# A change to a kernel

A Trainium2 kernel in raw Bass for eight cores. Each change is traced through the code before it is run; then its result is given, and at the end why.

## The inputs

From the reference program:

~~~python
D_MODEL = 1024
BATCH = 8
SEQ = 2048
DEPTH = 1
DEC_BATCH = 128
DEC_SEQ = 1
PAST_LEN = 16384
D_MIX = 2 * D_MODEL
SSD_WIDTH = (3 * D_MIX) // 4
SSD_HEAD_DIM = 64
SSD_HEADS = SSD_WIDTH // SSD_HEAD_DIM
SSD_GROUPS = 4
SSD_HEADS_PER_GROUP = SSD_HEADS // SSD_GROUPS
SSD_STATE = 64
SSD_CONV_W = 4
SSD_CHUNK = 128
CONV_DIM = SSD_WIDTH + 2 * SSD_GROUPS * SSD_STATE
POOL_WIDTH = D_MIX - SSD_WIDTH
POOL_WINDOWS = (2, 4, 8, 16)
POOL_GROUPS = len(POOL_WINDOWS)
POOL_GROUP_DIM = POOL_WIDTH // POOL_GROUPS
POOL_MAX = max(POOL_WINDOWS)
D_FF = 128 * ((8 * D_MODEL // 3 + 127) // 128)
FFN_CONV_W = 3
IN_COLS = SSD_WIDTH + CONV_DIM + SSD_HEADS + POOL_WIDTH
EPS = 1e-6
def setup_inputs(seed: int = 0) -> dict:
    key = jax.random.key(seed)
    ks = jax.random.split(key, 24)
    f32 = jnp.float32
    L = DEPTH
    def nrm(k, shape, scale):
        return jax.random.normal(k, shape, f32) * scale
    dt0 = jnp.exp(jax.random.uniform(ks[10], (L, SSD_HEADS), f32, math.log(1e-3), math.log(1e-1)))
    return {
        "x_prompt": nrm(ks[0], (BATCH, SEQ, D_MODEL), 1.0),
        "x_sample": nrm(ks[1], (DEC_BATCH, DEC_SEQ, D_MODEL), 1.0),
        "state_ssm": nrm(ks[2], (L, DEC_BATCH, SSD_HEADS, SSD_HEAD_DIM, SSD_STATE), 0.1),
        "state_conv": nrm(ks[3], (L, DEC_BATCH, SSD_CONV_W - 1, CONV_DIM), 1.0),
        "state_pool": nrm(ks[4], (L, DEC_BATCH, POOL_MAX - 1, POOL_WIDTH), 1.0),
        "state_ffn_conv": nrm(ks[5], (L, DEC_BATCH, FFN_CONV_W - 1, 2 * D_FF), 1.0),
        "norm1_w": 1.0 + nrm(ks[6], (L, D_MODEL), 0.02),
        "w_in": nrm(ks[7], (L, D_MODEL, IN_COLS), D_MODEL ** -0.5),
        "conv_w": nrm(ks[8], (L, SSD_CONV_W, CONV_DIM), SSD_CONV_W ** -0.5),
        "conv_b": nrm(ks[9], (L, CONV_DIM), 0.02),
        "dt_bias": dt0 + jnp.log(-jnp.expm1(-dt0)),
        "a_log": jnp.log(jax.random.uniform(ks[11], (L, SSD_HEADS), f32, 1.0, 16.0)),
        "d_skip": 1.0 + nrm(ks[12], (L, SSD_HEADS), 0.1),
        "ssd_norm_w": 1.0 + nrm(ks[13], (L, SSD_WIDTH), 0.02),
        "pool_w": nrm(ks[14], (L, POOL_GROUPS, POOL_GROUP_DIM, POOL_GROUP_DIM), POOL_GROUP_DIM ** -0.5),
        "pool_scale": 1.0 + nrm(ks[15], (L, POOL_WIDTH), 0.1),
        "w_out": nrm(ks[16], (L, D_MIX, D_MODEL), D_MIX ** -0.5),
        "norm2_w": 1.0 + nrm(ks[17], (L, D_MODEL), 0.02),
        "w_up": nrm(ks[18], (L, D_MODEL, 2 * D_FF), D_MODEL ** -0.5),
        "ffn_conv_w": nrm(ks[19], (L, FFN_CONV_W, 2 * D_FF), FFN_CONV_W ** -0.5),
        "ffn_conv_b": nrm(ks[20], (L, 2 * D_FF), 0.02),
        "w_down": nrm(ks[21], (L, D_FF, D_MODEL), D_FF ** -0.5),
        "final_norm_w": 1.0 + nrm(ks[22], (D_MODEL,), 0.02),
    }
~~~

## The kernel

This version passes the check below. Parts that the changes do not touch are left out, as marked.

~~~python
import contextlib
import numpy as np
import concourse.bass as bass
import concourse.mybir as mybir
from concourse.bass_utils import run_bass_kernel_spmd
F32 = mybir.dt.float32
BF16 = mybir.dt.bfloat16
AF = mybir.ActivationFunctionType
ALU = mybir.AluOpType
AX = mybir.AxisListType
NCORES = 8
D = 1024
SEQ = 2048
# ... lines 14 to 22 left out
INC = 4120
# ... lines 24 to 35 left out
    def did(self, *event):
        self.count += self.step
        self.table[event] = self.count
        return self.sem, self.step
    def after(self, *event):
        return self.sem, self.table.get(event, 1)
# ... lines 42 to 45 left out
def build_pass(table):
# ... lines 47 to 49 left out
    EI, EO = "ExternalInput", "ExternalOutput"
    x_p = dram("x_p", [SEQ, D], EI)
    x_s = dram("x_s", [NS, D], EI)
# ... lines 53 to 56 left out
    norm1_w = dram("norm1_w", [D // 128, 128], EI)
    w_in = dram("w_in", [D, INC], EI)
# ... lines 59 to 66 left out
    w_out = dram("w_out", [2 * D, D], EI)
    norm2_w = dram("norm2_w", [D // 128, 128], EI)
    w_up = dram("w_up", [D, 2 * DFF], EI)
    ffn_conv_w = dram("ffn_conv_w", [3 * 44, 128], EI)
    ffn_conv_b = dram("ffn_conv_b", [44, 128], EI)
    w_down = dram("w_down", [DFF, D], EI)
    final_norm_w = dram("final_norm_w", [1, D], EI)
    y_p = dram("y_p", [SEQ, D], EO)
    y_s = dram("y_s", [NS, D], EO)
# ... lines 76 to 83 left out
    x2s = dram("x2s", [SEQ + NS, D], "Internal")
# ... lines 85 to 94 left out
    def sb(stack, name, shape, dt=F32):
        return stack.enter_context(nc.sbuf_tensor(name, list(shape), dt))
# ... lines 97 to 103 left out
    vecA = sb(st, "vecA", [128, 112])
# ... lines 105 to 123 left out
    const_dve = signal("const_dve")
# ... lines 125 to 131 left out
    w_out_in = signal("w_out_in", 16)
    smp_pe = signal("smp_pe")
    smp_act = signal("smp_act")
    smp_dve = signal("smp_dve")
# ... lines 136 to 150 left out
    end_act = signal("end_act")
# ... lines 152 to 184 left out
    xin_ld = signal("xin_ld", 16)
# ... lines 186 to 217 left out
    ws = st.enter_context(contextlib.ExitStack())
    WA = sb(st, "WA", [128, 8 * INC + 16 * D], BF16)
# ... lines 220 to 224 left out
    up_block = {cc: b for b, (lo, hi) in enumerate(UPB) for cc in range(lo, hi)}
# ... lines 226 to 241 left out
    w_x_sb = WA[:, 0:8 * XW].rearrange("p (k c) -> p k c", k=8)
    w_z_sb = WA[:, 8 * XW:8 * INC].rearrange("p (k c) -> p k c", k=8)
    w_out_sb = WA[:, 8 * INC:8 * INC + 16 * D].rearrange("p (k c) -> p k c", k=16)
    pw16 = sb(ws, "pw16", [128, 4, 128], BF16)
    junk = sb(ws, "junk", [128, D], BF16)
    ssq = sb(ws, "ssq", [128, 8])
    ssq4 = sb(ws, "ssq4", [128, 4])
    Hs4 = sb(ws, "Hs4", [128, 4, 256])
    Hs = [Hs4[:, i, :].rearrange("p (a n) -> p a n", a=4) for i in range(2)]
    Tb = Hs4[:, 2, :].rearrange("p (a n) -> p a n", a=4)
    Pb = Hs4[:, 3, :].rearrange("p (a n) -> p a n", a=4)
    dtx_r = sb(ws, "dtx_r", [128, 3, P])
    y_r = sb(ws, "y_r", [128, 3, P])
    dec_r = sb(ws, "dec_r", [128, 3])
    B_r = sb(ws, "B_r", [128, NST])
# ... lines 257 to 262 stand in the diff
    hnTs = sb(sst, "hnTs", [128, 8, NS], BF16)
    dt_s = sb(sst, "dt_s", [NS, H])
    zs = sb(sst, "zs", [NS, SSDW])
    Rs = sb(sst, "Rs", [128, 16, NS])
    stc_tok = sb(sst, "stc_tok", [48, CONVD])
    stcT = sb(sst, "stcT", [128, 16, NS, 3])
    accs = sb(sst, "accs", [128, 16, NS])
    tmps = sb(sst, "tmps", [128, 16, NS])
    xa_s = sb(sst, "xa_s", [128, 16, NS])
    xbc_tok = sb(sst, "xbc_tok", [NS, CONVD])
    raw_tok = sb(sst, "raw_tok", [NS, CONVD])
    vTs = sb(sst, "vTs", [128, 4, NS])
    v_tok = sb(sst, "v_tok", [NS, POOLW])
    stp_tok = [sb(sst, f"stp_tok{i}", [120, POOLW]) for i in range(2)]
    stpT = sb(sst, "stpT", [128, 4, NS, 15])
# ... lines 278 to 288 left out
    vec_pieces = [
        (vecA[:, 0:112], [(norm1_w, 8), (norm2_w, 8), (conv_w, 64), (conv_b, 16), (ssd_norm_w, 12), (pool_scale, 4)]),
        (vecB[:, 0:88], [(ffn_conv_w[0:88, :], 88)]),
        (vecB[:, 88:176], [(ffn_conv_w[88:132, :], 44), (ffn_conv_b, 44)]),
    ]
    with nc.Block() as block:
        @block.sync
        def _(e):
            stp_flat = st_pool.rearrange("b j c -> (b j) c")
            for i, (dst, pieces) in enumerate(vec_pieces):
                if i:
                    e.wait_ge(*vec_tr.after(i - 1))
                r0 = 0
                for src, n in pieces:
                    e.dma_start(out=stage_v[r0:r0 + n, :], in_=src).then_inc(*vec_in[i].did(r0))
# ... lines 304 to 309 stand in the diff
                    e.dma_start(out=stc_tok[:], in_=st_conv.rearrange("b k c -> (b k) c")).then_inc(*stc_ld.did())
                    for q in range(2):
                        e.dma_start(out=stp_tok[q][:], in_=stp_flat[q * 120:(q + 1) * 120, :]).then_inc(*stp_ld.did(q))
            e.wait_ge(*smp_act.after("tok_raw", 3))
            e.dma_start(out=conv_s[:, 2, :], in_=raw_tok[:]).then_inc(*smp_out.did("conv"))
            e.wait_ge(*smp_act.after("v_tok"))
            e.dma_start(out=pool_s[:, 14, :], in_=v_tok[:]).then_inc(*smp_out.did("pool"))
            e.wait_ge(*smp_dve.after("dtx"))
            e.dma_start(out=scr_dtx, in_=dtx_s[:]).then_inc(*spread_st.did("dtx"))
            e.wait_ge(*smp_act.after("dec"))
            e.dma_start(out=scr_dec, in_=dec_s).then_inc(*spread_st.did("dec"))
            for rep in range(2):
                e.dma_start(out=scr_B[:, rep::2, :],
                            in_=xbc_tok[:, 1536:1792].rearrange("p (g n) -> p g n", g=4)).then_inc(*spread_st.did("B", rep))
                e.dma_start(out=scr_C[:, rep::2, :],
# ... lines 325 to 339 left out
        def _(e):
# ... lines 341 to 345 left out
            e.wait_ge(*const_made.after("tri1"))
            e.affine_select(tri[:], tri[:], [[1, 128]], ALU.is_ge, 0.0,
                            base=0, channel_multiplier=-1).then_inc(*const_made.did("tri"))
            e.memset(ones[:], 1.0).then_inc(*const_made.did("ones"))
            e.memset(negtri[:], NEGBIG).then_inc(*const_made.did("negtri1"))
            e.wait_ge(*const_made.after("negtri1"))
            e.affine_select(negtri[:], negtri[:], [[-1, 128]], ALU.is_gt, 0.0,
                            base=0, channel_multiplier=1).then_inc(*const_made.did("negtri"))
            e.iota(invc[:], [[1, 16]], base=1, channel_multiplier=0,
                   allow_small_or_imprecise_dtypes=True).then_inc(*const_made.did("invc"))
            for kc in range(8):
                e.dma_start(out=w_x_sb[:, kc, :],
                            in_=w_in[kc * 128:(kc + 1) * 128, SSDW:INC]).then_inc(*w_xbc_in.did(kc))
            for g in range(4):
                e.dma_start(out=pw16[:, g, :], in_=pool_w[g]).then_inc(*w_pool_in.did(g))
# ... lines 361 to 369 stand in the diff
                e.activation(col, col, AF.Ln, scale=1.0 / n, bias=eps_t[0:rows, :]).then_inc(*smp_act.did(ev, "ln"))
                e.wait_ge(*smp_act.after(ev, "ln"))
                e.activation(col, col, AF.Exp, scale=-0.5).then_inc(*smp_act.did(ev, "rstd"))
            e.wait_ge(*bc_in.total())
            e.activation(a_bc[:], a_bc[:], AF.Exp).then_inc(*const_act.did("a"))
            e.wait_ge(*xs_in_ld.after("norm"))
            e.activation(junk[0:NS, :], xs_in[:], AF.Square, accum_out=ssq[0:NS, 2:3]).then_inc(*smp_act.did("sq"))
            e.wait_ge(*const_dve.after("eps"))
            e.wait_ge(*smp_act.after("sq"))
            rstd(ssq[0:NS, 2:3], D, NS, "norm")
            e.wait_ge(*smp_act.after("norm", "rstd"))
            e.activation(xs_in[:], xs_in[:], AF.Copy, scale=ssq[0:NS, 2:3]).then_inc(*smp_act.did("xn"))
            e.wait_ge(*smp_dve.after("dt_bias"))
            e.activation(dt_s[:], dt_s[:], AF.Exp).then_inc(*smp_act.did("dt_exp"))
            e.wait_ge(*smp_act.after("dt_exp"))
# ... lines 385 to 389 left out
            for which, dst in (("tok_raw", raw_tok), ("tok_xbc", xbc_tok)):
                for q in range(4):
                    e.wait_ge(*smp_pe.after(which, q))
                    e.activation(dst[:, q * 512:(q + 1) * 512], ps[0:NS, q % 2, :],
# ... lines 394 to 398 left out
            e.activation(v_tok[:], ps[0:NS, 2, :], AF.Copy).then_inc(*smp_act.did("v_tok"))
            e.dma_start(out=pool_s[:, 0:14, :], in_=st_pool[:, 1:15, :]).then_inc(*old_st.did("pool"))
            for g in range(4):
                e.wait_ge(*smp_pe.after("pool", g))
                e.activation(ycatTs[:, 12 + g, :], ps[:, 7, 64 + g * NS:64 + (g + 1) * NS], AF.Copy,
                             scale=pscale[:, g:g + 1]).then_inc(*smp_act.did("pool", g))
            e.wait_ge(*smp_dve.after("dtA"))
            e.activation(dec_s, dtA_s, AF.Exp).then_inc(*smp_act.did("dec"))
            e.wait_ge(*smp_pe.after("z", 2))
            e.activation(zs[:], ps[0:NS, 3:6, :].rearrange("p a b -> p (a b)"), AF.Silu).then_inc(*smp_act.did("zs"))
        @block.vector
        def _(e):
            e.wait_ge(*const_made.after("tri"))
            e.tensor_copy(identb[:], ident[:]).then_inc(*const_dve.did("identb"))
            e.tensor_copy(tri16[:], tri[:]).then_inc(*const_dve.did("tri16"))
# ... lines 414 to 432 stand in the diff
                              ps[:, half, 0:384].rearrange("p (c x) -> p c x", c=8)).then_inc(*smp_dve.did("stcT", half))
            cw3 = vecA[:, 16:80].rearrange("p (k c) -> p k c", k=4)
# ... lines 435 to 440 stand in the diff
                            ALU.add).then_inc(*smp_dve.did("acc_b"))
            for k in range(3):
                e.wait_ge(*(smp_dve.after("acc", k - 1) if k else smp_dve.after("acc_b")))
                e.tensor_tensor(tmps[:], stcT[:, :, :, k], bcw(k), ALU.mult).then_inc(*smp_dve.did("tap", k))
# ... lines 445 to 450 stand in the diff
                              ps[:, c % 2, 0:240]).then_inc(*smp_dve.did("stpT", c))
            e.wait_ge(*smp_act.after("vTs"))
            for g in range(4):
                w = 2 << g
                e.wait_ge(*(smp_dve.after("mTs", g - 1) if g else smp_dve.after("stpT", 3)))
                e.tensor_reduce(wsum[:], stpT[:, g, :, 15 - (w - 1):15], AX.X, ALU.add).then_inc(*smp_dve.did("wred", g))
                e.wait_ge(*smp_dve.after("wred", g))
                e.tensor_tensor(wsum[:], wsum[:], vTs[:, g, :], ALU.add).then_inc(*smp_dve.did("wsum", g))
                e.wait_ge(*smp_dve.after("wsum", g))
                e.scalar_tensor_tensor(mTs[:, g, :], wsum[:], 1.0 / w, vTs[:, g, :],
                                       ALU.mult, ALU.subtract).then_inc(*smp_dve.did("mTs", g))
            e.wait_ge(*smp_act.after("dt"))
            e.tensor_tensor(dtA_s, dt_s[:], a_bc[0:NS, :], ALU.mult).then_inc(*smp_dve.did("dtA"))
            e.wait_ge(*smp_act.after("tok_xbc", 3))
            e.tensor_tensor(dtx_s[:].rearrange("p (h d) -> p h d", h=H),
                            xbc_tok[:, 0:SSDW].rearrange("p (h d) -> p h d", h=H),
                            bc(dt_s[:].unsqueeze(2), [NS, H, P]), ALU.mult).then_inc(*smp_dve.did("dtx"))
            e.tensor_tensor(xD_s[:].rearrange("p (h d) -> p h d", h=H),
                            xbc_tok[:, 0:SSDW].rearrange("p (h d) -> p h d", h=H),
                            bc(D_bc[0:NS, :].unsqueeze(2), [NS, H, P]), ALU.mult).then_inc(*smp_dve.did("xD"))
            e.wait_ge(*spread_ld.total())
            e.tensor_tensor(bc_r[:], B_r[:], C_r[:], ALU.mult).then_inc(*smp_dve.did("bc"))
            e.wait_ge(*smp_dve.after("bc"))
            e.tensor_reduce(cb_r[:], bc_r[:], AX.X, ALU.add).then_inc(*smp_dve.did("cb_r"))
# ... lines 475 to 486 stand in the diff
                    kc = half * 4 + q
                    t = e.transpose(ps[:, half, q * NS:(q + 1) * NS], xs_in[:, kc * 128:(kc + 1) * 128], ident[0:NS, 0:NS])
                t.then_inc(*smp_pe.did("hn_tr", half))
            e.wait_ge(*smp_dve.after("hn", 1))
            e.wait_ge(*w_xbc_in.total())
            for kc in range(8):
                m = e.matmul(ps[0:NS, 2, 0:H], hnTs[:, kc, :], w_x_sb[:, kc, 2048:2072], start=kc == 0, stop=kc == 7)
            m.then_inc(*smp_pe.did("dt"))
            for c in range(16):
                col = c * 128
                for kc in range(8):
# ... lines 498 to 503 stand in the diff
                    t = e.transpose(ps[:, half, q * 48:(q + 1) * 48],
                                    stc_tok[0:48, (half * 8 + q) * 128:(half * 8 + q + 1) * 128], ident[0:48, 0:48])
                t.then_inc(*smp_pe.did("stc_tr", half))
            e.wait_ge(*smp_dve.after("stcT", 1))
            e.wait_ge(*smp_act.after("Rs"))
            for which, src in (("tok_raw", Rs), ("tok_xbc", xa_s)):
                if which == "tok_xbc":
                    e.wait_ge(*smp_act.after("xa"))
                for q4 in range(4):
                    if (which, q4) not in (("tok_raw", 0), ("tok_raw", 1)):
                        e.wait_ge(*smp_act.after("tok_raw" if which == "tok_raw" or q4 < 2 else "tok_xbc", (q4 - 2) % 4))
# ... lines 515 to 520 stand in the diff
                for kc in range(8):
                    m = e.matmul(ps[:, 7, c * NS:(c + 1) * NS], w_x_sb[:, kc, col:col + 128], hnTs[:, kc, :],
                                 start=kc == 0, stop=kc == 7)
            m.then_inc(*smp_pe.did("v"))
            e.wait_ge(*smp_act.after("vTs"))
            for q in range(4):
                t = e.transpose(ps[0:NS, 2, q * 128:(q + 1) * 128], vTs[:, q, :], ident[:])
            t.then_inc(*smp_pe.did("v_tr"))
            e.wait_ge(*stp_ld.total())
            e.wait_ge(*smp_act.after("tok_xbc", 3))
            for c in range(4):
                if c >= 2:
                    e.wait_ge(*smp_dve.after("stpT", c - 2))
                for i in range(2):
                    t = e.transpose(ps[:, c % 2, i * 120:(i + 1) * 120], stp_tok[i][0:120, c * 128:(c + 1) * 128],
                                    ident[0:120, 0:120])
                t.then_inc(*smp_pe.did("stp_tr", c))
            e.wait_ge(*w_pool_in.total())
            for g in range(4):
                e.wait_ge(*smp_dve.after("mTs", g))
                if g:
                    e.wait_ge(*smp_act.after("pool", g - 1))
                e.matmul(ps[:, 7, 64 + g * NS:64 + (g + 1) * NS], pw16[:, g, :], mTs[:, g, :]).then_inc(*smp_pe.did("pool", g))
            e.wait_ge(*w_z_in.total())
            for g3 in range(3):
                for kc in range(8):
                    m = e.matmul(ps[0:NS, 3 + g3, :], hnTs[:, kc, :], w_z_sb[:, kc, g3 * 512:(g3 + 1) * 512],
                                 start=kc == 0, stop=kc == 7)
                m.then_inc(*smp_pe.did("z", g3))
# ... lines 550 to 556 stand in the diff
    Cz = [sb(pst, f"Cz{i}", [128, 4, T1], BF16) for i in range(2)]
    hnT = [hnA[:, i] for i in range(2)]
    Rst = [sb(pst, f"Rst{i}", [128, 3 + T1]) for i in range(4)]
    Acc6 = sb(pst, "Acc6", [128, 6 * T1])
    Acc = [Acc6[:, i * T1:(i + 1) * T1] for i in range(6)]
    xc = [sb(pst, f"xc{i}", [128, 4, T1], BF16) for i in range(2)]
    halo = sb(pst, "halo", [128, 16, 3])
    BT16 = sb(pst, "BT16", [128, 2, T1], BF16)
    V = sb(pst, "V", [128, 4, 15 + T1])
    SA = [sb(pst, f"SA{g}", [128, 15 + T1]) for g in range(2)]
    SB = sb(pst, "SB", [128, 15 + T1])
    mT16 = sb(pst, "mT16", [128, 4, T1], BF16)
    dt_tok = [sb(pst, f"dt_tok{i}", [128, 2 * H]) for i in range(2)]
    lndt = [sb(pst, f"lndt{i}", [128, 2 * H]) for i in range(2)]
    sm = [sb(pst, f"sm{i}", [128, 3, 2 * H]) for i in range(2)]
    nacum = [sb(pst, f"nacum{i}", [128, 2 * H]) for i in range(2)]
    dtA = sb(pst, "dtA", [128, 2 * H])
    dtA16 = [sb(pst, f"dtA16{i}", [128, 2, 2 * H], BF16) for i in range(2)]
    w2 = [sb(pst, f"w2{i}", [128, 2 * H]) for i in range(2)]
    cdecH = [sb(pst, f"cdecH{i}", [128, 2, 12]) for i in range(2)]
    xw = sb(pst, "xw", [128, SSDW], BF16)
    CBsb = sb(pst, "CBsb", [128, 4, 128], BF16)
    EM = [sb(pst, f"EM{i}", [128, 4, 128], BF16) for i in range(4)]
    y1b = sb(pst, "y1b", [128, 2, 512], BF16)
    xD = sb(pst, "xD", [128, 2, 512], BF16)
    D16 = sb(pst, "D16", [128, H], BF16)
    ss = [sb(pst, f"ss{i}", [128, 5]) for i in range(2)]
    prime = sb(pst, "prime", [128, 1])
    H32 = sb(pst, "H32", [128, 768])
    H16 = sb(pst, "H16", [128, 768], BF16)
    ycatS = sb(pst, "ycatS", [128, 12, 128], BF16)
    ycatP = sb(pst, "ycatP", [128, 4, T1], BF16)
# ... lines 589 to 592 left out
    NCH = SEQ // 128
    SUMS = []
# ... lines 595 to 611 left out
    def is_normed(c):
        return 0 <= c < NCH + 4
# ... lines 614 to 633 left out
    def wait(e, sig, *event):
        if event in sig.table:
            e.wait_ge(*sig.after(*event))
    y_tok = Acc6[0:NS, :]
    x_smp = xin[0:NS, :]
# ... lines 639 to 642 left out
    with nc.Block() as block:
# ... lines 644 to 761 left out
        def out_proj(e, c, lo, hi):
            if not is_chunk(c):
                return
            for i in range(lo, hi):
                hh, kc = i // 16, i % 16
                if i == 0:
                    if c == 0:
                        e.wait_ge(*w_out_in.total())
# ... lines 770 to 777 left out
                m = e.matmul(ps[:, 6 + hh, :], lhs, w_out_sb[:, kc, hh * 512:(hh + 1) * 512], start=kc == 0, stop=kc == 15)
                if kc == 15:
                    m.then_inc(*out_mm.did(c, hh))
        def hn_transpose(e, c, half):
            if not is_normed(c):
# ... lines 783 to 787 left out
            for i in range(4):
                kc = half * 4 + i
                m = e.transpose(ps[:, 3 - half, i * 128:(i + 1) * 128], xin[:, kc * 128:(kc + 1) * 128], ident[:])
# ... lines 791 to 847 left out
        def sample_transpose(e):
            e.wait_ge(*end_act.after("yn"))
# ... lines 850 to 854 left out
        def sample_out(e):
            e.wait_ge(*end_dve.after("ycat"))
            for hh in range(2):
                for kc in range(16):
                    m = e.matmul(ps[0:NS, 4 + hh, :], ycatTs[:, kc, :], w_out_sb[:, kc, hh * 512:(hh + 1) * 512],
# ... lines 860 to 874 left out
        def _(e):
# ... lines 876 to 947 left out
        def end_scales(e, c):
# ... lines 949 to 953 left out
            for a in range(2):
                src = sm[t % 2][a * 64:(a + 1) * 64, 2, :].rearrange("p (j jj x) -> p j jj x", j=2, jj=2)
                dst = cdecH[t % 2][a * 64:(a + 1) * 64, :, :].rearrange("p j (jj r) -> p j jj r", jj=2)
                m = e.activation(dst, src[:, :, :, 6 * a:6 * a + 6], AF.Copy)
# ... lines 958 to 989 left out
        def group_silu(e, c, i):
# ... lines 991 to 1005 left out
            if q == 3:
                wait(e, cb_mmed, 2 * t - 1)
                wait(e, chan_tr, t - 1, 3)
                dst = BT16[:, gi - 12, :]
            else:
                m = 3 * t + q - 2
                wait(e, chan_tr, m // 3, m % 3)
                dst = xc[(3 * t + q) % 2][:, gi % 4, :]
            e.activation(dst, Acc[n % 6], AF.Silu, bias=cb(gi)).then_inc(*chan_act.did(t, gi))
# ... lines 1015 to 1024 left out
        def hn_square(e, c):
            if not is_normed(c):
                return
            e.wait_ge(*xin_ld.after(c))
            wait(e, norm_act, c - 1, "sq")
            wait(e, y_act, c - 5, "sq", 1)
# ... lines 1031 to 1033 left out
            e.activation(junk[:], xin[:], AF.Square, scale=D ** -0.5, accum_out=ss[c % 2][:, 4:5]).then_inc(*norm_act.did(c, "sq"))
        def rstd(e, c):
            cols = slice(0 if is_chunk(c - 1) else 4, 5 if is_normed(c + 4) else 4)
# ... lines 1037 to 1039 left out
            wait(e, y_act, c - 1, "sq", 1)
            wait(e, y_dve, c - 1, "sq", 3)
            wait(e, norm_act, c + 4, "sq")
# ... lines 1043 to 1045 left out
        def hn_scale(e, c):
            if not is_normed(c):
                return
            wait(e, norm_act, c - 4, "rstd")
            e.activation(xin[:], xin[:], AF.Copy, scale=ss[c % 2][:, 4:5]).then_inc(*norm_act.did(c, "xn"))
# ... lines 1051 to 1071 left out
            if not is_chunk(c + 1):
                return
            wait(e, proj_mm, "z", c, b)
            wait(e, y_tr, c - 1, b)
            e.activation(zy[(c + 1) % 2][:, b * 512:(b + 1) * 512], ps[:, proj_bank("z", c, b), :],
                         AF.Silu).then_inc(*proj_free.did("z", c, b))
        def state_cast(e, c):
            if not is_chunk(c) or c == NCH - 1:
                return
            wait(e, ssd_dve, c, "state", 1)
            wait(e, ssd_mm, c, "yoff", 2)
            e.activation(H16[:], H32[:], AF.Copy).then_inc(*ssd_act.did(c, "H16"))
        def y_square(e, c, g):
            if not is_chunk(c):
                return
# ... lines 1087 to 1093 stand in the diff
            if not is_chunk(c) or c % 2 == 0:
                return
            t = c // 2
            wait(e, pool_mm, t, half)
            wait(e, out_mm, c - 2, 1)
            for g in (2 * half, 2 * half + 1):
                m = e.activation(ycatP[:, g, :], ps[:, proj_bank("p", c, half), (g % 2) * T1:(g % 2 + 1) * T1], AF.Copy,
                                 scale=pscale[:, g:g + 1])
            m.then_inc(*proj_free.did("p", c, half))
        def cb_copy(e, c):
            if not is_chunk(c):
                return
            wait(e, cb_mmed, c)
            wait(e, ssd_dve, c - 1, "M", 5)
            e.activation(CBsb[:].rearrange("p g l -> p (g l)"), ps[:, 7, :], AF.Copy).then_inc(*cb_act.did(c))
        def sample_rstd(e):
            e.wait_ge(*end_ld.after("y"))
            for g in range(4):
                if g:
                    e.wait_ge(*end_act.after("sq", g - 1))
                else:
                    e.wait_ge(*norm_act.after(NCH + 3, "sq"))
                    e.wait_ge(*y_act.after(NCH - 2, "sq", 1))
                e.activation(junk[0:NS, 0:384], y_tok[:, g * 384:(g + 1) * 384], AF.Square,
                             accum_out=ssq4[0:NS, g:g + 1]).then_inc(*end_act.did("sq", g))
            col = ssq4[0:NS, :]
            e.wait_ge(*end_act.after("sq", 3))
            e.activation(col, col, AF.Ln, scale=1.0 / 384, bias=eps_t[0:NS, :]).then_inc(*end_act.did("ln"))
            e.wait_ge(*end_act.after("ln"))
            e.activation(col, col, AF.Exp, scale=-0.5).then_inc(*end_act.did("rstd"))
            e.wait_ge(*end_act.after("rstd"))
            for g in range(4):
                yg = y_tok[:, g * 384:(g + 1) * 384]
                m = e.activation(yg, yg, AF.Copy, scale=ssq4[0:NS, g:g + 1])
            m.then_inc(*end_act.did("yn"))
# ... lines 1129 to 1133 left out
            e.wait_ge(*tail_pe.after("pool"))
            e.activation(tail_pool[0:15, :], ps[0:15, 4, :], AF.Copy).then_inc(*tail_act.did("pool"))
        @block.scalar
        def _(e):
            for c in SLOTS:
                exp_sums(e, c)
                decay_exp(e, c, 0)
                chan_tok(e, c - 1, 2 if c % 2 == 0 else None)
                group_tap(e, c - 1, 8)
                decay_exp(e, c, 1)
                group_tap(e, c - 1, 9)
                end_scales(e, c)
                y_square(e, c - 1, 0)
                y_square(e, c - 1, 1)
                decay_exp(e, c, 2)
# ... lines 1149 to 1161 stand in the diff
                    group_silu(e, c - 1, 6)
                    group_silu(e, c - 1, 7)
                gate_silu(e, c, 0)
                group_tap(e, c, 2)
                group_silu(e, c, 0)
                group_silu(e, c, 1)
                pool_scale_out(e, c, 0)
                group_tap(e, c, 3)
                hn_scale(e, c + 4)
                gate_silu(e, c, 1)
                group_tap(e, c, 4)
                group_silu(e, c, 2)
                group_silu(e, c, 3)
                group_tap(e, c, 5)
                group_silu(e, c, 4)
# ... lines 1177 to 1200 left out
        def y_off(e, c, b):
# ... lines 1202 to 1206 left out
            wait(e, y_dve, c - 1, "sq", 3)
# ... lines 1208 to 1255 left out
        def y_square2(e, c, g):
# ... lines 1257 to 1259 left out
            wait(e, y_dve, c - 1, "sq", 3) if g == 2 else wait(e, y_dve, c, "sq", 2)
            yg = zy[c % 2][:, g * 384:(g + 1) * 384]
            e.scalar_tensor_tensor(y1b[:, c % 2, 0:384], yg, 1.0 / 384, yg, ALU.mult, ALU.mult,
                                   accum_out=ss[(c + 1) % 2][:, g:g + 1]).then_inc(*y_dve.did(c, "sq", g))
# ... lines 1264 to 1293 left out
        def hn_evict(e, c, half):
            if not is_normed(c):
# ... lines 1296 to 1352 left out
        def window_mean(e, c, g):
# ... lines 1354 to 1356 left out
            wait(e, win_pool, t, "sum", LASTSUM[g])
# ... lines 1358 to 1368 left out
        def state_step(e, c, k):
            for i in steps(c)[k:k + 1]:
                s, rows = step_rows(i)
                wait(e, h_pool, i, "hc")
                e.tensor_reduce(y_r[:, s, rows], Pb, AX.X, ALU.add).then_inc(*h_dve.did(i, "y"))
                wait(e, h_pool, i, "xb")
                e.scalar_tensor_tensor(Hs[i % 2], Hs[i % 2], dec_r[:, s:s + 1], Tb,
                                       ALU.mult, ALU.add).then_inc(*h_dve.did(i, "h"))
        def sample_gated(e):
# ... lines 1378 to 1385 left out
            e.tensor_tensor(flat, flat, Hs4[:, 0, 0:3 * P], ALU.add).then_inc(*h_dve.did("D"))
            e.wait_ge(*h_dve.after("D"))
# ... lines 1388 to 1400 left out
        def _(e):
            e.tensor_copy(D16[:], D_bc[:]).then_inc(*init_dve.did())
            for c in SLOTS:
                chunk_scales(e, c)
                y_off(e, c, 0)
                mix(e, c, 0)
                y_off(e, c, 1)
                mix(e, c, 1)
                state_step(e, c, 0)
                gated(e, c, 0)
                mix(e, c, 2)
                y_scale2(e, c - 1)
                y_off(e, c, 2)
                mix(e, c, 3)
                residual(e, c - 2, 0)
                gated(e, c, 1)
# ... lines 1417 to 1423 stand in the diff
                gated(e, c, 2)
                y_evict(e, c - 1, 0)
                y_evict(e, c - 1, 1)
                window_mean(e, c, 0)
                window_mean(e, c, 2)
# ... lines 1429 to 1438 stand in the diff
                window_mean(e, c, 1)
                window_mean(e, c, 3)
                hn_evict(e, c + 4, 1)
                dt_bias_add(e, c)
                dt_sums(e, c)
                b_evict(e, c)
# ... lines 1445 to 1450 stand in the diff
            residual(e, NCH - 1, 1)
        def history_load(e, n):
            if not 0 <= n < 16 * NT1:
                return
            wait(e, conv_dve, n - 4, 2)
            wait(e, conv_pool, n - 4, "save")
            wait(e, conv_pool, n - 16, "save")
            wait(e, init_pool, "halo")
            e.tensor_copy(Rst[n % 4][:, 0:3], halo[:, CONV_ORDER[n % 16], :]).then_inc(*conv_pool.did(n, "load"))
        def history_save(e, n):
            wait(e, conv_act, n, "raw")
            e.wait_ge(*conv_pool.after(n, "load"))
            e.tensor_copy(halo[:, CONV_ORDER[n % 16], :], Rst[n % 4][:, T1:T1 + 3]).then_inc(*conv_pool.did(n, "save"))
        def weigh_x(e, c):
# ... lines 1465 to 1482 left out
        def window_sum(e, c, n):
            g, step, lo, src, dst = SUMS[n]
# ... lines 1485 to 1492 left out
            if step > 1:
                e.wait_ge(*win_pool.after(t, "sum", n - 1))
            else:
                wait(e, win_pool, t, "shift", g)
            e.tensor_tensor(dst[:, lo:L], src[:, lo:L], src[:, lo - step:L - step], ALU.add).then_inc(*win_pool.did(t, "sum", n))
        def window_shift(e, c, g):
# ... lines 1499 to 1502 left out
            wait(e, win_pool, t - 1, "sum", LASTSUM[g])
            e.tensor_copy(V[:, g, 0:15], V[:, g, T1:T1 + 15]).then_inc(*win_pool.did(t, "shift", g))
        def state_terms(e, c, k):
            for i in steps(c)[k:k + 1]:
                s, rows = step_rows(i)
# ... lines 1508 to 1511 left out
                e.tensor_tensor(Tb, bc(dtx_r[:, s, rows].unsqueeze(2), [128, PC, NST]), bc(B_r[:].unsqueeze(1), [128, PC, NST]),
                                ALU.mult).then_inc(*h_pool.did(i, "xb"))
        @block.gpsimd
        def _(e):
# ... lines 1516 to 1525 left out
            for c in SLOTS:
# ... lines 1527 to 1538 left out
                for i in range(10):
# ... lines 1540 to 1543 left out
                        weigh_x(e, c)
                    if i == 0 and c == NCH - 2:
                        load_up(e, 2)
                    elif i == 0 and c == NCH - 1:
                        wait(e, proj_mm, "z", NCH - 2, 2)
                        load_up(e, 5)
                    if i == 1:
                        state_terms(e, c, 1)
                    elif i == 4:
                        state_terms(e, c, 2)
                    for n in ((0, 3, 4), (1, 2, 5), (6, 7), (8, 9), (), (), (), (), (), ())[i]:
                        window_sum(e, c, n)
                    if i == 5:
                        window_shift(e, c, 0)
                        window_shift(e, c, 2)
# ... lines 1559 to 1564 stand in the diff
                    load_up(e, 0)
                    load_up(e, 1)
                elif c == NCH - 2:
                    load_up(e, 3)
                    load_up(e, 4)
                elif c == NCH - 1:
                    load_up(e, 6)
                    load_up(e, 7)
            wait(e, out_mm, NCH - 1, 1)
            for b in range(UP_EARLY, len(UPB)):
                load_up(e, b)
        def rows_in(e, c):
            wait(e, x2_st, c - 1)
            wait(e, win_dve, 0)
            e.dma_start(out=xres[:], in_=x_p[c * 128:(c + 1) * 128, :]).then_inc(*xres_ld.did(c))
# ... lines 1580 to 1582 left out
        def state_load(e, i):
            if i >= NIT:
                return
            s, rows = step_rows(i)
            if i >= 2:
                e.wait_ge(*h_st[i % 2].after(i - 2))
            e.dma_start(out=Hs4[:, i % 2, :], in_=ssm_in[:, s, rows.start * NST:rows.stop * NST]).then_inc(*h_ld[i % 2].did(i))
        def state_store(e, i):
            s, rows = step_rows(i)
            e.wait_ge(*h_dve.after(i, "h"))
            e.dma_start(out=ssm_out[:, s, rows.start * NST:rows.stop * NST], in_=Hs4[:, i % 2, :]).then_inc(*h_st[i % 2].did(i))
        def sample_back(e, src, i, what):
            e.wait_ge(*h_st[i].after(NIT - 2 + i))
            e.dma_start(out=Hs4[:, i, 0:3 * P], in_=src.rearrange("b (j f) -> (b j) f", j=8)).then_inc(*end_ld.did(what))
        @block.sync
        def _(e):
            state_load(e, 0)
            state_load(e, 1)
            for c in SLOTS:
# ... lines 1602 to 1608 stand in the diff
                    e.dma_start(out=xin[:], in_=(x_p if c + 4 < NCH else x2s)[r0:r0 + 128, :]).then_inc(*xin_ld.did(c + 4))
                if is_chunk(c - 2):
                    rows_in(e, c - 2)
                for k, i in enumerate(steps(c)):
                    if k == 1 and is_chunk(c - 2):
                        rows_out(e, c - 2)
                    state_store(e, i)
                    state_load(e, i + 2)
                if not steps(c) and is_chunk(c - 2):
                    rows_out(e, c - 2)
                if c == NCH - 3:
                    sample_back(e, scr_xD, 0, "D")
                    sample_back(e, scr_z, 1, "z")
                elif c == NCH - 2:
                    e.wait_ge(*h_dve.after("gated"))
# ... lines 1624 to 1643 left out
    pst.close()
    ws.close()
    fst = contextlib.ExitStack()
    w_dn_sb = sb(fst, "w_dn_sb", [128, 22, D], BF16)
    halo2 = sb(fst, "halo2", [128, 44, 2])
    ssq2 = sb(fst, "ssq2", [128, 8])
    fnw_bc = sb(fst, "fnw_bc", [128, D])
# ... lines 1651 to 1655 left out
    xb = sb(fst, "xb", [128, 2, D])
    xr = WA[:, up_at:up_at + 4 * D].bitcast(F32).rearrange("p (a b) -> p a b", a=2)
# ... lines 1658 to 1669 left out
    SJ = 4
# ... lines 1671 to 1680 left out
    with nc.Block() as block:
# ... lines 1682 to 1706 left out
        def norm_rows(e, t, j, n):
            x, sq = xb[0:n, j % 2, :], ssq2[0:n, j:j + 1]
# ... lines 1709 to 1712 left out
            e.activation(junk2[0:n], halves(x), AF.Square, accum_out=sq).then_inc(*f_norm_act.did(t, j, "sq"))
            e.wait_ge(*f_norm_act.after(t, j, "sq"))
            e.activation(sq, sq, AF.Ln, scale=1.0 / D, bias=eps_t[0:n, :]).then_inc(*f_norm_act.did(t, j, "ln"))
            e.wait_ge(*f_norm_act.after(t, j, "ln"))
            e.activation(sq, sq, AF.Exp, scale=-0.5).then_inc(*f_norm_act.did(t, j, "rstd"))
            e.wait_ge(*f_norm_act.after(t, j, "rstd"))
            e.activation(x, x, AF.Copy, scale=sq).then_inc(*f_norm_act.did(t, j, "xn"))
        def final_rstd(e, t, j):
            n = 128 if j < SJ else NS
            sq = ssq2[0:n, 5 + j % 2:6 + j % 2]
# ... lines 1723 to 1725 left out
            e.activation(junk2[0:n], halves(xr[0:n, j % 2, :]), AF.Square, accum_out=sq).then_inc(*dn_act.did(t, j, "sq"))
            e.wait_ge(*dn_act.after(t, j, "sq"))
            e.activation(sq, sq, AF.Ln, scale=1.0 / D, bias=eps_t[0:n, :]).then_inc(*dn_act.did(t, j, "ln"))
            e.wait_ge(*dn_act.after(t, j, "ln"))
            e.activation(sq, sq, AF.Exp, scale=-0.5).then_inc(*dn_act.did(t, j, "rstd"))
# ... lines 1731 to 1746 left out
        def hn_evict2(e, t, j, n):
            dst = hnA[:, j // 2, :, j % 2 * 128:j % 2 * 128 + n] if j < SJ else hnS[:]
            for half in range(2):
                e.wait_ge(*f_hn_tr.after(t, j, half))
                e.tensor_tensor(dst[:, half * 4:half * 4 + 4, :],
# ... lines 1752 to 1798 left out
        def _(e):
# ... lines 1800 to 1836 left out
        def _(e):
            e.memset(halo2[:], 0.0).then_inc(*halo2_made.did())
            e.wait_ge(*halo2_made.after())
            for t in range(NT2):
                for fc in range(22):
# ... lines 1842 to 1849 left out
                    for half in range(2):
# ... lines 1851 to 1854 left out
                        elif t:
                            e.wait_ge(*up_dve.after(t - 1, 20 + fc, half, 1))
                            if fc == 1:
                                e.wait_ge(*dn_act.after(t - 1, 3, "sq"))
# ... lines 1859 to 1865 left out
        def _(e):
# ... lines 1867 to 1910 left out
        def _(e):
# ... lines 1912 to 1959 left out
        def _(e):
# ... lines 1961 to 2022 left out
def kernel(x_prompt, x_sample, state_ssm, state_conv, state_pool, state_ffn_conv,
           norm1_w, w_in, conv_w, conv_b, dt_bias, a_log, d_skip, ssd_norm_w,
           pool_w, pool_scale, w_out, norm2_w, w_up, ffn_conv_w, ffn_conv_b, w_down,
# ... lines 2026 to 2030 left out
    shared = {
# ... lines 2032 to 2041 left out
        "w_out": f(w_out)[0],
# ... lines 2043 to 2047 left out
        "final_norm_w": f(final_norm_w).reshape(1, D),
# ... lines 2049 to 2052 left out
    for c in range(NCORES):
        sl = slice(c * NS, (c + 1) * NS)
        m = dict(shared)
        m["x_p"] = xp[c]
# ... lines 2057 to 2067 left out
    y_sample = cat("y_s").reshape(NCORES * NS, 1, D)
# ... lines 2069 to 2078 left out
~~~

## The check

Each version is built for the chip and then run in the instruction-level simulator with its race detector on. The run must end, and the outputs must be finite and agree with the reference within bounds. A version can fail by a data race, a semaphore race, a deadlock, NaN or inf, wrong values, a read of memory that it has not written, or a refusal by the build. The simulator fills memory that was never written with NaN and refuses most reads of bytes that still belong to an earlier tile. The race detector takes semaphore waits and drains, with what follows from them, as order. Queue order serves between TensorE's matmuls and transposes, except in the row-tile case below; on another engine it does not order a compute instruction's write after an earlier compute instruction's read, whatever the distance. It also counts as data races, when nothing orders them, two engines on one PSUM bank and 32-partition quadrant, reads included; two matmuls from different row tiles of one tiling mode into one bank and quadrant; and two Pool instructions in which different Q7 cores both read or both write the same 16 partitions, the cores being counted from each operand's start partition. A wait on an engine's compute instruction covers its earlier compute instructions. Most reads of SBUF or PSUM bytes last written under another tensor's name are refused, padding included.

## Change 1, to the kernel above

~~~diff
--- before.py
+++ after.py
@@ -257,6 +257,7 @@
     C_r = sb(ws, "C_r", [128, NST])
     cb_r = sb(ws, "cb_r", [128, 1])
     ycatTs = sb(ws, "ycatTs", [128, 16, NS], BF16)
+    xin = sb(ws, "xin", [128, D])
     sst = contextlib.ExitStack()
     stage_v = sb(sst, "stage_v", [128, 128])
     xs_in = sb(sst, "xs_in", [NS, D])
@@ -304,6 +305,7 @@
                     r0 += n
                 if i == 0:
                     e.dma_start(out=xs_in[:], in_=x_s).then_inc(*xs_in_ld.did("norm"))
+                    e.dma_start(out=xin[:], in_=x_p[0:128, :]).then_inc(*xin_ld.did(0))
                     e.dma_start(out=a_bc[:], in_=a_log.partition_broadcast(128)).then_inc(*bc_in.did("a"))
                     e.dma_start(out=dtb_bc[:], in_=dt_bias.partition_broadcast(128)).then_inc(*bc_in.did("dtb"))
                     e.dma_start(out=D_bc[:], in_=d_skip.partition_broadcast(128)).then_inc(*bc_in.did("D"))
@@ -361,9 +363,6 @@
             for kc in range(8):
                 e.dma_start(out=w_z_sb[:, kc, :],
                             in_=w_in[kc * 128:(kc + 1) * 128, 0:SSDW]).then_inc(*w_z_in.did(kc))
-            for kc in range(16):
-                e.dma_start(out=w_out_sb[:, kc, :],
-                            in_=w_out[kc * 128:(kc + 1) * 128, :]).then_inc(*w_out_in.did(kc))
         @block.scalar
         def _(e):
             def rstd(col, n, rows, ev):
@@ -414,19 +413,23 @@
             e.memset(eps_t[:], EPS).then_inc(*const_dve.did("eps"))
             e.wait_ge(*const_made.after("invc"))
             e.reciprocal(invc[:], invc[:]).then_inc(*const_dve.did("invc"))
-            for i, (dst, pieces) in enumerate(vec_pieces):
+            def vectors(i):
+                dst, pieces = vec_pieces[i]
                 e.wait_ge(*vec_tr.after(i))
                 e.tensor_copy(dst, ps[:, 7, 0:sum(n for _, n in pieces)]).then_inc(*const_dve.did("vec", i))
+            vectors(0)
             e.wait_ge(*const_act.after("a"))
             e.tensor_scalar(a_bc[:], a_bc[:], -1.0, None, ALU.mult).then_inc(*const_dve.did("a"))
             for half in range(2):
                 e.wait_ge(*smp_pe.after("hn_tr", half))
+                e.wait_ge(*const_dve.after("a"))
                 e.tensor_tensor(hnTs[:, half * 4:half * 4 + 4, :],
                                 ps[:, half, 0:4 * NS].rearrange("p (k t) -> p k t", k=4),
                                 bc(n1w[:, half * 4:half * 4 + 4].unsqueeze(2), [128, 4, NS]),
                                 ALU.mult).then_inc(*smp_dve.did("hn", half))
             e.wait_ge(*smp_pe.after("dt"))
             e.tensor_tensor(dt_s[:], ps[0:NS, 2, 0:H], dtb_bc[0:NS, :], ALU.add).then_inc(*smp_dve.did("dt_bias"))
+            vectors(1)
             for half in range(2):
                 e.wait_ge(*smp_pe.after("stc_tr", half))
                 e.tensor_copy(stcT[:, half * 8:half * 8 + 8, :, :].rearrange("p c b k -> p c (b k)"),
@@ -435,6 +438,7 @@
             def bcw(k):
                 return bc(cw3[:, k, :].unsqueeze(2), [128, 16, NS])
             e.wait_ge(*smp_act.after("Rs"))
+            e.wait_ge(*const_dve.after("vec", 0))
             e.tensor_tensor(accs[:], Rs[:], bcw(3), ALU.mult).then_inc(*smp_dve.did("acc", 3))
             e.wait_ge(*smp_dve.after("acc", 3))
             e.tensor_tensor(accs[:], accs[:], bc(vecA[:, 80:96].unsqueeze(2), [128, 16, NS]),
@@ -445,6 +449,7 @@
                 e.wait_ge(*smp_dve.after("tap", k))
                 e.tensor_tensor(accs[:], accs[:], tmps[:],
                                 ALU.add).then_inc(*smp_dve.did(*(("acc", k) if k < 2 else ("conv",))))
+            vectors(2)
             for c in range(4):
                 e.wait_ge(*smp_pe.after("stp_tr", c))
                 e.tensor_copy(stpT[:, c, :, :].rearrange("p b j -> p (b j)"),
@@ -475,12 +480,13 @@
         @block.tensor
         def _(e):
             e.wait_ge(*const_made.after("ident"))
-            for i, (dst, pieces) in enumerate(vec_pieces):
-                rows = sum(n for _, n in pieces)
+            def vectors(i):
+                rows = sum(n for _, n in vec_pieces[i][1])
                 e.wait_ge(*vec_in[i].total())
                 if i:
                     e.wait_ge(*const_dve.after("vec", i - 1))
                 e.transpose(ps[:, 7, 0:rows], stage_v[0:rows, :], ident[0:rows, 0:rows]).then_inc(*vec_tr.did(i))
+            vectors(0)
             e.wait_ge(*smp_act.after("xn"))
             for half in range(2):
                 for q in range(4):
@@ -498,6 +504,7 @@
                     m = e.matmul(ps[:, 6, c * NS:(c + 1) * NS], w_x_sb[:, kc, col:col + 128], hnTs[:, kc, :],
                                  start=kc == 0, stop=kc == 7)
             m.then_inc(*smp_pe.did("xbc"))
+            vectors(1)
             e.wait_ge(*stc_ld.after())
             for half in range(2):
                 for q in range(8):
@@ -515,6 +522,7 @@
                     for q in range(4):
                         t = e.transpose(ps[0:NS, q4 % 2, q * 128:(q + 1) * 128], src[:, q4 * 4 + q, :], ident[:])
                     t.then_inc(*smp_pe.did(which, q4))
+            vectors(2)
             e.wait_ge(*const_dve.after("vec", 2))
             for c in range(4):
                 col = 2072 + c * 128
@@ -550,7 +558,6 @@
     sst.close()
     pst = contextlib.ExitStack()
     xres = sb(pst, "xres", [128, D])
-    xin = sb(pst, "xin", [128, D])
     zy = [sb(pst, f"zy{i}", [128, SSDW]) for i in range(2)]
     x_tok = [sb(pst, f"x_tok{i}", [128, 2, SSDW], BF16) for i in range(2)]
     Bz = [sb(pst, f"Bz{i}", [128, 2, 4, 128], BF16) for i in range(2)]
@@ -1087,7 +1094,7 @@
             wait(e, y_dve, c, "gated", g)
             wait(e, norm_act, c + 4, "sq") if g == 0 else wait(e, y_act, c, "sq", 0)
             if c == NCH - 1:
-                wait(e, end_act, "sq", 3)
+                e.wait_ge(*end_act.after("sq", 3))
             e.activation(junk[:, 0:384], zy[c % 2][:, g * 384:(g + 1) * 384], AF.Square, scale=384 ** -0.5,
                          accum_out=ss[(c + 1) % 2][:, g:g + 1]).then_inc(*y_act.did(c, "sq", g))
         def pool_scale_out(e, c, half):
@@ -1149,13 +1156,13 @@
                 group_tap(e, c, 0)
                 hn_square(e, c + 4)
                 rstd(e, c)
-                if c == NCH - 1:
-                    sample_rstd(e)
                 decay_exp(e, c, 3)
                 y_scale(e, c - 1, 1)
                 group_tap(e, c, 1)
                 decay_exp(e, c, 4)
                 decay_exp(e, c, 5)
+                if c == NCH - 1:
+                    sample_rstd(e)
                 softplus(e, c)
                 silu_table(e, c)
                 if c % 2:
@@ -1417,7 +1424,6 @@
                 mix(e, c, 4)
                 mix(e, c, 5)
                 conv(e, c, (0, 1))
-                state_step(e, c, 1)
                 residual(e, c - 2, 1)
                 if c == NCH:
                     sample_residual(e)
@@ -1429,10 +1435,10 @@
                 conv(e, c, (2, 3))
                 state_add(e, c, 0)
                 state_add(e, c, 1)
+                state_step(e, c, 1)
                 y_evict(e, c - 1, 2)
                 dt_split(e, c)
                 conv(e, c, (4, 5))
-                state_step(e, c, 2)
                 if c == NCH - 2:
                     sample_gated(e)
                 hn_evict(e, c + 4, 0)
@@ -1445,6 +1451,7 @@
                 conv(e, c, (6, 7))
                 y_square2(e, c, 2)
                 y_square2(e, c, 3)
+                state_step(e, c, 2)
                 if c == NCH - 1:
                     sample_evict(e)
             residual(e, NCH - 1, 0)
@@ -1559,6 +1566,10 @@
                     elif i == 7:
                         window_shift(e, c, 1)
                         window_shift(e, c, 3)
+                if c in (-2, -1):
+                    for q in range(2 * c + 4, 2 * c + 6):
+                        e.dma_start(out=w_out_sb[:, 4 * q:4 * q + 4, :],
+                                    in_=w_out[q * 512:(q + 1) * 512, :].rearrange("(k p) c -> p k c", p=128)).then_inc(*w_out_in.did(q))
                 if c == NCH - 3:
                     wait(e, proj_mm, "g", NCH - 3, 9)
                     wait(e, dt_mm, NT1 - 1, "dt")
@@ -1602,7 +1613,7 @@
                 if c == NCH:
                     wait(e, hn_tr, NCH + 3, 1)
                     e.dma_start(out=x_smp, in_=x_s).then_inc(*end_ld.did("x"))
-                if is_normed(c + 4):
+                if is_normed(c + 4) and c + 4:
                     wait(e, hn_tr, c + 3, 1)
                     wait(e, x2_st, c + 4 - NCH)
                     r0 = (c + 4) % NCH * 128
~~~

### Trace

1. Hunks in order.
 - `xin` [128, 1024] F32 (4096 B per partition) goes into `ws`.
 - First-block sync loads `xin` from `x_p[0:128]`, event `xin_ld.did(0)`.
 - The 16 `w_out` DMAs leave the first block's gpsimd.
 - DVE: the `vec_pieces` loop splits into `vectors(0..2)`, plus waits on `const_dve` "a" and ("vec", 0).
 - PE: the same split for the bank 7 transposes.
 - `xin` leaves `pst`.
 - `y_square` uses an unconditional wait on `end_act`.
 - ACT: `sample_rstd` moves after `decay_exp(e, c, 5)`.
 - DVE: `state_step` 1 and 2 move later.
 - Pool: `w_out` arrives as four DMAs in slots -2 and -1.
 - Main sync skips the load for c + 4 == 0.

2. Space and lifetime of `xin`. In the main block `ws` grows by 4096 B and `pst` shrinks by 4096 B, so the total stands. The first block grows by 4 KiB: `WA` is (32960+16384)*2 = 98688 B, the printed `sst` tensors come to about 56 KB, and `ws` without `xin` to about 10 KB. The remaining tensors are on lines left out, so the total cannot be formed; the growth is small. `ws` outlives `sst` and `pst`, so the bytes written under the name `xin` in block one are read under that name in the main block.

3. Is row block 0 loaded before it is read? `xin_ld.did(0)` gives 16; `hn_square` does `e.wait_ge(*xin_ld.after(c))`, so c = 0 waits for 16. The main loop at c = -4 has c + 4 = 0, hence no second load. At c = -3 it does `wait(e, hn_tr, c + 3, 1)`, that is hn_tr(0, 1), before it overwrites `xin` and raises the semaphore to 32. hn_tr(0, 1) follows the wait on 16, so only one increment group is in flight. No first-block instruction shown reads `xin`. Ordered.

4. `w_out` layout. q = 0,1 at c = -2 and 2,3 at c = -1. Each destination is `[:, 4q:4q+4, :]`, [128, 4, 1024]; the source rows q*512 + k*128 + p go to partition p, slot 4q+k. That equals the old mapping row = kc*128 + p. At q = 3 the rows are 1536..2047 and the slots 12..15. The F32 to BF16 cast is issued from GpSimd, the engine that the Trainium skill requires for a casting DMA. Four DMAs add 64 in all.

5. Does a reader get ahead of those loads? PE at `out_proj` c = 0, i = 0 does `e.wait_ge(*w_out_in.total())`, and `sample_out` reads much later on PE. One question stays: if `total()` returned only the count emitted so far, the PE body, which is written before the main gpsimd body, would see 0. Its definition is among lines 42 to 45, left out. `after` reads a table handed to `build_pass(table)`, which serves forward references such as `vec_tr.after(i - 1)` in sync; printed lines do not show `total` failing. It cannot be decided here. Pool in slots -2 and -1 needs nothing from `out_proj(0)`, so the late load makes no cycle on the printed lines. `load_up` into that region is later, its last part behind `wait(e, out_mm, NCH - 1, 1)`.

6. Vector split, bank 7. PE `vectors(0)` runs first; DVE copies it. PE then does hn transposes (banks 0,1), dt (bank 2), xbc (bank 6), and `vectors(1)` after waiting for ("vec", 0). DVE order is vec 0, a, hn, dt_bias, vec 1, stcT. PE order is hn_tr, dt, xbc, vec_tr(1), stc_tr. Each DVE item but "a", which waits for ACT, needs an earlier PE item; no cross. PE `vectors(2)` waits for ("vec", 1), overwriting bank 7 only after DVE has read it. The v matmuls into bank 7 still follow `const_dve.after("vec", 2)`. So no two engines meet on bank 7 here.

7. Could `vectors(2)` deadlock? PE reaches it after tok_xbc, which needs `smp_act` "xa", which needs DVE "conv". DVE calls `vectors(2)` after "conv", and stpT(0) after that. PE issues stp_tr after waiting for ("vec", 2). The chain runs forward. Sync reuses `stage_v` for i = 2 after vec_tr(1), itself after xbc; the `xs_in`, `stc_tok` and `stp_tok` loads stand under `if i == 0`, so they are already issued.

8. Are the vectors ready for their readers? `n1w`, the conv taps, the conv bias and `pscale` are in piece 0 (vecA). DVE hn waits for `const_dve` "a", which comes after vec 0 on the same engine and so covers it; accs adds ("vec", 0). ACT's `pscale` use waits for smp_pe pool(g), behind mTs and all of that. vecB is the FFN conv data, not needed by the printed sample code.

9. `sample_rstd` moved. It needs `norm_act(NCH+3, "sq")`, issued by `hn_square(c + 4)` earlier in slot NCH-1, and `y_act(NCH-2, "sq", 1)`, issued earlier still. `y_square(NCH-1, 0)` runs in slot NCH and waits for end_act ("sq", 3), which comes before it on ACT. The `junk` writes therefore stay ordered. PE's `sample_transpose` waits for "yn"; its slot position is left out. If it stood ahead of the matmuls behind `decay_exp` 3 to 5, a cycle would exist; DVE's `sample_evict`, at the very end of slot NCH-1, does not suggest that.

10. `state_step(c, 1)` now follows `window_mean` 0 and 2, `conv` (2,3) and both `state_add`. Pool issues `state_terms(c, 1)` at i = 1 and all window sums by i = 3, before `state_terms(c, 2)` at i = 4, which may block on step 1. So the window sums cannot hang on it. `state_add` needs PE products of `weigh_x`, whose trip number is left out; `weigh_x` precedes `state_terms` inside a trip, so in any trip up to 4 `state_terms(c, 2)` does not hold it up. The printed lines show no cycle.

11. `state_step(c, 2)` at slot end. Sync's `state_store` waits for ("h") only after xin(c+4) and `rows_in(c-2)` are issued, so `hn_evict(c + 4)` and `residual` are not starved. `rows_out(c-2)` at k == 1 waits on work that DVE issues without these steps. At slot NCH-3 `sample_back` waits for the stores NIT-2 and NIT-1, so every step must already belong to slots up to NCH-3; slot NCH-2 has none, and `sample_gated` there is not overtaken. The reads of `Pb`, `Tb` and `Hs` keep their `h_pool` waits ("hc", "xb"), independent of position.

12. Weighing. Layouts, bank 7 order, the `xin` handover and the step moves close on printed lines. Unresolved are the first block's SBUF total, `total()`, the trip of `weigh_x` and PE's sample slot, none of which shows a fault. The riskiest new access is PE reading `w_out_sb`, now loaded in the main block, closed by `e.wait_ge(*w_out_in.total())`. The forecast is a pass.

Verdict before the run: it passes the check (chance of passing: 76 in 100).

### Result

The version passed the check.

## Why change 1 passed

A near version failed with a data race:

~~~text
RaceCondition: Single-core race (core 0)
READ(vecA) without proper synchronization with prior op WRITE(vecA) which is DVE instruction #5, but this READ is only synchronized with DVE instructions through #3.
Prior Instruction I-186 : DVE TensorCopy out=[dt.float32@vecA_set:[[112, 128], [1, 112]]] in=[dt.float32@ps_set+3584:[[4096, 128], [1, 112]]]  update:S[const_dve]++1
Current Instruction I-190 : DVE TensorTensor out=[dt.bfloat16@hnTs_set:[[128, 128], [1, 64]]] in=[dt.float32@ps_set:[[4096, 128], [1, 64]], dt.float32@vecA_set:[[112, 128], [1, 4], [0, 16]]] op=AluOpType.mult  update:S[smp_dve]++1
Prior Instruction Traceback:
  File
~~~

From that version to this one:

~~~diff
--- before.py
+++ after.py
@@ -423,4 +423,5 @@
             for half in range(2):
                 e.wait_ge(*smp_pe.after("hn_tr", half))
+                e.wait_ge(*const_dve.after("a"))
                 e.tensor_tensor(hnTs[:, half * 4:half * 4 + 4, :],
                                 ps[:, half, 0:4 * NS].rearrange("p (k t) -> p k t", k=4),
@@ -438,4 +439,5 @@
                 return bc(cw3[:, k, :].unsqueeze(2), [128, 16, NS])
             e.wait_ge(*smp_act.after("Rs"))
+            e.wait_ge(*const_dve.after("vec", 0))
             e.tensor_tensor(accs[:], Rs[:], bcw(3), ALU.mult).then_inc(*smp_dve.did("acc", 3))
             e.wait_ge(*smp_dve.after("acc", 3))
~~~

The weak place is the DVE multiply that forms `hnTs`: it reads `n1w`, a part of `vecA` that DVE itself writes in `vectors(0)`. In the kernel before, the loop over `vec_pieces` gave a round trip: PE waited for `const_dve.after("vec", i - 1)` before `vec_tr(1)`, and DVE waited for that transpose. After the split, PE goes from `vectors(0)` straight to the hn transposes, so the wait on `hn_tr` no longer proves the copy done.

`e.wait_ge(*const_dve.after("a"))` restores the order. "a" follows vec 0 on DVE, and a wait on an engine's compute instruction covers its earlier compute instructions (the check's rule).

The near version lacks that line. Its message names I-186, the copy into `vecA` from PSUM with 112 columns, against I-190, the multiply into `hnTs`. The five printed increments identb, tri16, eps, invc, vec 0 make the copy DVE #5. "Only synchronized through #3" fits eps, likely reached through ACT's `const_dve.after("eps")`, then `xn`, then `hn_tr`.

The Trainium skill says that DVE's drain does not make a same-engine read-after-write safe, but also that one intervening DVE op removed the stale read in its measurement. Here `tensor_scalar` on `a_bc` stands between, so harm on a chip is doubtful (not run).

The trace in hindsight. The forecast was right. Step 8 decided it: the wait on "a" covers vec 0 before `n1w` is read. It did not say that the split had removed the earlier PE round trip, and step 12 picked `w_out_sb` as the riskiest access instead.

Step 2 is false in one number: "about 56 KB" for the printed `sst` tensors; they add up to 53,088 B.

Steps 5 (`total()`), 7 (the wait before "xa"), 9 (PE's sample slot), 10 (the trip of `weigh_x`) and 11 (what `rows_out` waits for) rested on left-out lines or inference. The pass settles for this check the doubts over `total()`, space, and a cycle through the sample slot or the state steps.

To carry over. When a block of copies is split so that instructions run between its parts, list which later reads relied on the removed cross-engine round trip, and check that a wait still covers each same-engine DVE write before its read.
